# A change to a kernel

A Trainium2 kernel in Tile. Each change is traced through the code before it is run; then its result is given, and at the end why.

## The inputs

From the reference program:

~~~python
D_MODEL = 1024
BATCH = 1
SEQ = 256
DEPTH = 2
DEC_BATCH = 1
DEC_SEQ = 32
PAST_LEN = 128
CHUNK = 64
HEAD_DIM = 64
N_HEADS = D_MODEL // HEAD_DIM
HA = N_HEADS // 2
HB = N_HEADS - HA
HC = N_HEADS
A_PAST_CHUNKS = 8
A_PAST = A_PAST_CHUNKS * CHUNK
A_BAND = A_PAST + CHUNK
REL_CLIP = 128
N_REL = 2 * REL_CLIP + 1
Q_BLOCK = 128
N_MEM = 256
XA_HEADS = 4
XA_HEAD_DIM = D_MODEL // XA_HEADS
D_FF = -(-8 * D_MODEL // (3 * 256)) * 256
N_EVEN = (DEPTH + 1) // 2
N_ODD = DEPTH // 2
FORGET_BIAS = 2.0
RMS_EPS = 1e-6
NEG_INF = -1e30
kernel_name = 'hybrid_stream_encoder_step'
_drawn_inputs = setup_inputs
def setup_inputs(seed: int = 0) -> dict:
    key = jax.random.key(seed)
    ks = iter(jax.random.split(key, 32))
    def nrm(shape, scale=1.0):
        return scale * jax.random.normal(next(ks), shape, jnp.float32)
    a_rows = min(A_PAST, PAST_LEN)
    d_in = D_MODEL ** -0.5
    inp = {}
    inp['x_prompt'] = nrm((BATCH, SEQ, D_MODEL))
    inp['x_sample'] = nrm((DEC_BATCH, DEC_SEQ, D_MODEL))
    inp['cache_a_k'] = nrm((N_EVEN, DEC_BATCH, a_rows, HA, HEAD_DIM))
    inp['cache_a_v'] = nrm((N_EVEN, DEC_BATCH, a_rows, HA, HEAD_DIM))
    inp['cache_b_k'] = nrm((N_EVEN, DEC_BATCH, PAST_LEN, HB, HEAD_DIM))
    inp['cache_b_v'] = nrm((N_EVEN, DEC_BATCH, PAST_LEN, HB, HEAD_DIM))
    inp['cache_c_k'] = nrm((N_ODD, DEC_BATCH, PAST_LEN, HC, HEAD_DIM))
    inp['cache_c_v'] = nrm((N_ODD, DEC_BATCH, PAST_LEN, HC, HEAD_DIM))
    inp['cache_c_logf'] = jax.nn.log_sigmoid(FORGET_BIAS + nrm((N_ODD, DEC_BATCH, PAST_LEN, HC)))
    inp['cache_mem_k'] = nrm((DEPTH, DEC_BATCH, N_MEM, XA_HEADS, XA_HEAD_DIM))
    inp['cache_mem_v'] = nrm((DEPTH, DEC_BATCH, N_MEM, XA_HEADS, XA_HEAD_DIM))
    inp['mem_prompt'] = nrm((BATCH, N_MEM, D_MODEL))
    inp['w_in_ab'] = nrm((N_EVEN, D_MODEL, 3 * (HA + HB) * HEAD_DIM), d_in)
    inp['w_out_ab'] = nrm((N_EVEN, (HA + HB) * HEAD_DIM, D_MODEL), ((HA + HB) * HEAD_DIM) ** -0.5)
    inp['rel_bias_a'] = nrm((N_EVEN, N_REL, HA), 0.1)
    inp['w_in_c'] = nrm((N_ODD, D_MODEL, 3 * HC * HEAD_DIM + HC), d_in)
    inp['b_f_c'] = FORGET_BIAS + nrm((N_ODD, HC), 0.1)
    inp['w_out_c'] = nrm((N_ODD, HC * HEAD_DIM, D_MODEL), (HC * HEAD_DIM) ** -0.5)
    inp['g_mix'] = 1.0 + nrm((DEPTH, D_MODEL), 0.05)
    inp['g_xattn'] = 1.0 + nrm((DEPTH, D_MODEL), 0.05)
    inp['g_mem'] = 1.0 + nrm((DEPTH, D_MODEL), 0.05)
    inp['w_xq'] = nrm((DEPTH, D_MODEL, D_MODEL), d_in)
    inp['w_xk'] = nrm((DEPTH, D_MODEL, D_MODEL), d_in)
    inp['w_xv'] = nrm((DEPTH, D_MODEL, D_MODEL), d_in)
    inp['w_xo'] = nrm((DEPTH, D_MODEL, D_MODEL), d_in)
    inp['g_ffn'] = 1.0 + nrm((DEPTH, D_MODEL), 0.05)
    inp['w_gate'] = nrm((DEPTH, D_MODEL, D_FF), d_in)
    inp['w_up'] = nrm((DEPTH, D_MODEL, D_FF), d_in)
    inp['w_down'] = nrm((DEPTH, D_FF, D_MODEL), D_FF ** -0.5)
    inp['g_final'] = 1.0 + nrm((D_MODEL,), 0.05)
    return inp
def setup_inputs(seed=0):
    import zlib
    import numpy as np
    out = dict(_drawn_inputs(seed))
    spreads = {}
    factors = {'rel_bias_a': 5.102, 'g_xattn': 7.811}
    for name, (base, spread) in spreads.items():
        noise = np.random.default_rng([zlib.crc32(name.encode()), seed]).standard_normal(out[name].shape)
        drawn = base * np.exp(spread * noise) if base else spread * noise
        out[name] = __import__('jax').numpy.asarray(drawn.astype(out[name].dtype))
    for name, factor in factors.items():
        out[name] = (out[name] * factor).astype(out[name].dtype)
    return out
~~~

## The kernel

This version passes the check below. Parts that the changes do not touch are left out, as marked.

~~~python
from contextlib import ExitStack
import concourse.bass as bass
import concourse.tile as tile
from concourse import mybir
from concourse._compat import with_exitstack
from concourse.masks import make_identity
F32 = mybir.dt.float32
F32R = mybir.dt.float32r
I32 = mybir.dt.int32
BF16 = mybir.dt.bfloat16
AF = mybir.ActivationFunctionType
ALU = mybir.AluOpType
P = 128
NT = 288
NP = 256
NS = 32
# ... lines 17 to 21 left out
def encoder_step(ctx: ExitStack, tc: tile.TileContext, a):
    nc = tc.nc
    cst = ctx.enter_context(tc.tile_pool(name="cst", bufs=1))
    wp = ctx.enter_context(tc.tile_pool(name="wp", bufs=4))
    big = ctx.enter_context(tc.tile_pool(name="big", bufs=1))
    tk = ctx.enter_context(tc.tile_pool(name="tk", bufs=74))
    wk = ctx.enter_context(tc.tile_pool(name="wk", bufs=8))
# ... lines 29 to 31 left out
    V, S, G, T, DMA = nc.vector, nc.scalar, nc.gpsimd, nc.tensor, nc.sync
# ... lines 33 to 36 left out
    def tok(s, dt=F32):
        return tk.tile([P, NT], dt, tag="t", name=name(s))
# ... lines 39 to 44 left out
    def acc(s):
        return ps.tile([P, 512], F32, tag="pj", bufs=4, name=name(s))
    def att(s):
        return ps.tile([P, 512], F32, tag="at", bufs=4, name=name(s))
    def mm(out, lhsT, rhs, start=True, stop=True):
        return T.matmul(out, lhsT, rhs, start=start, stop=stop, skip_group_check=True)
# ... lines 51 to 55 left out
    first = [wp.tile([P, 1024], F32, tag="st", bufs=4, name=f"first{i}") for i in range(3)]
# ... lines 57 to 80 left out
    G.affine_select(out=ntri, in_=ntri, pattern=[[-1, P]], compare_op=ALU.is_ge, fill=0.0, base=0, channel_multiplier=1)
    ntrir = cst.tile([P, P], F32R, name="ntrir")
    nones = cst.tile([P, P], F32, name="nones")
    G.memset(nones, -1.0)
    tri1 = cst.tile([P, NP], F32, name="tri1")
    G.memset(tri1, 1.0)
    G.affine_select(out=tri1, in_=tri1, pattern=[[1, NP]], compare_op=ALU.is_ge, fill=0.0, base=0, channel_multiplier=-1)
    mdiag = cst.tile([P, P], BF16, name="mdiag")
    G.memset(mdiag, 0.0)
    G.affine_select(out=mdiag, in_=mdiag, pattern=[[1, P]], compare_op=ALU.is_gt, fill=NEG, base=0, channel_multiplier=-1)
    msamp = cst.tile([P, 64], BF16, name="msamp")
    G.memset(msamp, 0.0)
    G.affine_select(out=msamp, in_=msamp, pattern=[[0, 2], [1, NS]], compare_op=ALU.is_gt, fill=NEG, base=0, channel_multiplier=-1)
    odd = cst.tile([P, 2], F32, name="odd")
    G.memset(odd, 0.0)
    for h in range(4):
        G.memset(odd[32 * h:32 * h + 32, h % 2:h % 2 + 1], 1.0)
    G.tensor_copy(line[:, 0:128], line[:, 128:129].to_broadcast([8, 128]))
    G.dma_start(lined, line)
    warm = ps.tile([P, 512], F32, tag="at", bufs=4, name="warm")
    for i in range(32):
        warmed = T.matmul(warm[:, 0:P], identb, identb, start=i == 0, stop=i == 31)
    ident = cst.tile([P, P], F32, name="ident")
    fold = cst.tile([P, 2, 32], F32, name="fold")
    fold4 = cst.tile([P, 16], F32, name="fold4")
    def more_constants():
        by_head = ident.rearrange("p (j i q) -> p j i q", j=2, i=2)
# ... lines 108 to 127 left out
    def together(ins):
        tc.keep_in_program_order(ins)
# ... lines 130 to 132 left out
    def unit(src):
        st = wp.tile([P, 1024], F32, tag="st", bufs=4, name=name("st"))
        loads.append(DMA.dma_start(st, src).ins)
        w = unit_tiles()
        split_weights(st, w, hold=True)
        return w
    def mm3(out, w, blk, h, k, start, stop):
        b = slice(blk * P, blk * P + P)
        first = mm(out, w[0][:, b], h[0][k], start, False)
        mm(out, w[0][:, b], h[1][k], False, False)
        mm(out, w[1][:, b], h[0][k], False, stop)
        return first
    def project(src, h, n=NT, begun=None, few=False):
        w, p = begun or (unit(src), acc("pj"))
        for k in range(BEGIN if begun else 0, KT):
            i = mm3(p[:, :n], w, k, h, k, k == 0, k == KT - 1)
            if k == 0:
                began.append(i.ins)
# ... lines 151 to 154 left out
    def begin(srcs, cur):
        out = []
        for src in srcs:
            w, p = unit(src), acc("pj")
            for k in range(BEGIN):
                mm3(p[:, :NT], w, k, cur.h, k, k == 0, False)
                if out and k == 2:
                    cur.scale()
            out.append((w, p))
        return out
    active = []
    fine, quiet = [False], [False]
    units = [0]
    def wait(n):
        u = units[0] + n
        yield 1
        while units[0] < u:
            yield 1
    def tick(n=1):
# ... lines 174 to 176 left out
        for g in list(active):
            if next(g, 0) == 0:
                active.remove(g)
    def store(dst, t):
        G.dma_start(dst, t)
    def start(g):
        next(g)
        active.append(g)
    def finish():
        while active:
            tick()
    class Norm:
        def __init__(self, n=NT, hurry=False):
            self.n, self.acc, self.parts, self.hurry = n, [None, None], 0, hurry
            self.tiles = [0, 128] + ([n - 128] if n > 256 else [])
        def add(self, xb, eng=None):
            q = tok("sq")
            S.activation(q[:, :self.n], xb[:, :self.n], AF.Square)
            self.parts += 1
            eng = eng or (V if self.parts == KT else G)
            i = int(self.parts == KT and self.hurry)
            if self.acc[i] is None:
                self.acc[i] = q
                return
            s = tok("ssq")
            b, c = self.acc[i][:, :self.n], q[:, :self.n]
# ... lines 203 to 206 left out
            self.acc[i] = s
        def rsqrt(self, v, y, t, out):
            V.tensor_scalar(y.bitcast(I32), v.bitcast(I32), -0.5, 1595932665.0, op0=ALU.mult, op1=ALU.add)
            V.tensor_tensor(t, y, y, ALU.mult)
            V.scalar_tensor_tensor(t, t, -0.375 * 0.703952253, v, op0=ALU.mult, op1=ALU.mult)
            V.scalar_tensor_tensor(y, t, 0.375 * 0.703952253 * 2.38924456, y, op0=ALU.add, op1=ALU.mult)
            V.tensor_tensor(t, y, y, ALU.mult)
            V.scalar_tensor_tensor(t, t, 64.0 / 9.0, v, op0=ALU.mult, op1=ALU.mult)
            V.scalar_tensor_tensor(t, t, -10.0 / 3.0, t, op0=ALU.add, op1=ALU.mult)
            self.last = V.scalar_tensor_tensor(out, t, 5.0, y, op0=ALU.add, op1=ALU.mult)
        def wide(self):
            hi, lo = split(self.acc[0], tok("qh", F32R), tok("ql", F32R), V)
# ... lines 219 to 221 left out
            r = big.tile([P, NT], F32, tag="rstd", bufs=2, name=name("rstd"))
            self.rsqrt(p, tok("y"), tok("nt"), r)
            return r
        def columns(self, between=None):
            p, tiles = att("nrm"), self.tiles
            for part in self.acc:
                if part is not None:
                    for i, t in enumerate(tiles):
                        strips = [slice(0, P)] if i < 2 or not self.hurry else [slice(NS * q, NS * q + NS) for q in range(4)]
                        for b in strips:
                            w = part[:, t:t + 128] if len(strips) == 1 else part[:, NP:NT]
                            self.summed = mm(p[b, 2 * i:2 * i + 2], w, mean1, part is self.acc[0] and i == 0, False)
# ... lines 234 to 239 left out
    def split_scaled(xb, g, n=NT, act=False):
        hi, lo = tok("hh", F32R), tok("hl", F32R)
        if act:
            S.activation(hi[:, :n], xb[:, :n], AF.Copy, scale=g)
        else:
            V.tensor_scalar(hi[:, :n], xb[:, :n], g, None, op0=ALU.mult)
        V.scalar_tensor_tensor(lo[:, :n], xb[:, :n], g, hi[:, :n].bitcast(F32), op0=ALU.mult, op1=ALU.subtract)
        return hi, lo
    class Next:
        def __init__(self, gi):
            self.gi, self.norm, self.h, self.waiting = gi, Norm(hurry=gi == 8), ([], []), []
        def block(self, m, start=False):
            g = gain[:, self.gi * KT + m:self.gi * KT + m + 1]
            if self.gi < 8:
                hi, lo = split_scaled(x[m], g, act=True)
                self.h[0].append(hi)
                self.h[1].append(lo)
            else:
                t = tok("xg")
                V.tensor_scalar(t, x[m], g, None, op0=ALU.mult)
                self.h[0].append(t)
# ... lines 261 to 264 left out
        def first_scale(self):
            y = self.norm.columns()
            yield 1
            yield 1
            p = att("nr")
            for i, t in enumerate(self.norm.tiles):
                a0 = 256 if i == 2 else t
                mm(p[:, a0:t + 128], y[:, 2 * i:2 * i + 1].to_broadcast([P, P]), ident[:, a0 - t:P], i == 0, True)
            self.r = big.tile([P, NT], F32, tag="rstd", bufs=2, name=name("rstd"))
            r = S.copy(self.r, p[:, :NT])
            done = [f() for f in self.waiting]
            self.waiting = None
            behind.append(self.norm.last.ins)
            yield 1
            behind.extend([r.ins, done[-1].ins])
        def then(self, f):
            if self.waiting is None:
                f()
            else:
                self.waiting.append(f)
    EARLY = 3
    BEGIN = 6
    def out_project(wsrc, o, nxt, late):
        early = [k for k in range(KT) if k not in late]
        ws, pp = [], []
        for m in range(EARLY):
            ws.append(unit(wsrc[m]))
            pp.append(acc("op"))
            for k in early:
                mm3(pp[m][:, :NT], ws[m], k, o, k, k == early[0], False)
            tick(0.5 if fine[0] else 1)
        finish()
        for m in range(KT):
            if m < EARLY:
                w, p, ks = ws[m], pp[m], late
            else:
                w, p, ks = unit(wsrc[m]), acc("op"), early + late
            for k in ks:
                mm3(p[:, :NT], w, k, o, k, k == early[0], k == late[-1])
            V.tensor_tensor(x[m], x[m], p[:, :NT], ALU.add)
            nxt.block(m)
    def split(t, hi, lo, eng=G):
        S.copy(hi, t)
        eng.tensor_tensor(lo, t, hi.bitcast(F32), ALU.subtract)
        return hi, lo
# ... lines 310 to 316 left out
    def v_natural(v):
        p = acc("vt")
        T.transpose(p[:, 0:128], v[:, 0:128], ident)
        T.transpose(p[:, 128:256], v[:, 128:256], ident)
        T.transpose(p[0:NS, 256:384], v[:, 256:288], ident)
        vn = wk.tile([P, 384], F32, tag="vn", bufs=5, name=name("vn"))
        S.copy(vn[:, 0:256], p[:, 0:256])
        S.copy(vn[0:NS, 256:384], p[0:NS, 256:384])
        return vn
    def softmax(s, cols, bias, out, at=None):
        n, rows = len(cols), out.shape[0]
        st = small("st")[0:rows]
        for i, (c0, c1) in enumerate(cols):
            mx, sm = st[:, i:i + 1], st[:, n + i:n + i + 1]
            if bias is None:
                V.tensor_reduce(mx, s[:, c0:c1], axis=mybir.AxisListType.X, op=ALU.max, negate=True)
                S.activation(out[:, c0:c1], s[:, c0:c1], AF.Exp, bias=mx, accum_out=sm)
            else:
                b0 = at[i] if at else c0
                V.tensor_tensor_reduce(out=out[:, c0:c1], in0=s[:, c0:c1], in1=bias[:, b0:b0 + c1 - c0], scale=-1.0, scalar=3e38,
                                       op0=ALU.add, op1=ALU.min, accum_out=mx)
                S.activation(out[:, c0:c1], out[:, c0:c1], AF.Exp, bias=mx, scale=-1.0, accum_out=sm)
        V.reciprocal(st[:, 2 * n:3 * n], st[:, n:2 * n])
        for i, (c0, c1) in enumerate(cols):
            last = V.tensor_scalar(out[:, c0:c1], out[:, c0:c1], st[:, 2 * n + i:2 * n + i + 1], None, op0=ALU.mult)
        return last
# ... lines 343 to 349 stand in the diff
            s = att("sc")
            mm(s[:, 0:128], q0[r], k[r, 0:128])
            mm(s[:, 128:384], q1[r], k[r, 0:256])
# ... lines 353 to 358 stand in the diff
            not_before(T.transpose(t[:, 0:128], e[hd][:, 0:128], ident), last.ins)
            T.transpose(t[:, 128:256], e[hd][:, 128:256], ident)
            T.transpose(t[:, 256:384], e[hd][:, 256:384], ident)
            w.append(work("pt"))
            if falling:
# ... lines 364 to 367 left out
        yield from wait(1)
        prompt_pv(w, vn, oh, ol)
    def prompt_pv(w, vn, oh, ol):
        po = att("po")
        for hd in range(2):
            r = slice(64 * hd, 64 * hd + 64)
# ... lines 374 to 380 stand in the diff
            q = qs[j][r, 0:32] if falling else qs[j][r, 256:288]
            mm(s[pr, 0:128], q, ck[j][r])
# ... lines 383 to 389 stand in the diff
        w = work("pts")
        wq, tq = (u[:, 0:256].rearrange("p (h q) -> p h q", q=NS)[:, :, ::-1 if falling and u is t else 1] for u in (w, t))
# ... lines 392 to 399 stand in the diff
            c, n = at(j, hd)
            mm(po[32 * h:32 * h + 32, 0:64], w[:, c:c + 32], cv[j][:, 64 * hd:64 * hd + 64], True, False)
        for h in range(4):
            j, hd = h // 2, h % 2
            c, n = at(j, hd)
            mm(po[32 * h:32 * h + 32, 0:64], w[0:NS, n:n + 32], vns[j][0:NS, 256 + 64 * hd:320 + 64 * hd], False, True)
# ... lines 406 to 412 stand in the diff
            split_o(pt[:, 32 * j:32 * j + 32], o[0][j][:, 256:288], o[1][j][:, 256:288])
    def stick_logs(zs):
        ab = work2("ab")
        c = 0
        for z, n, _ in zs:
# ... lines 418 to 420 left out
        S.activation(ab[:, :c], ab[:, :c], AF.Ln, bias=1.0)
        c = 0
        for z, n, _ in zs:
# ... lines 424 to 439 left out
    def stick_prompt(q, k, v, vns, j, oh, ol):
        vn = vns[j] = v_natural(v)
        zz = [att("zb") for _ in range(2)]
        for k0, q0, c0, c1 in ((0, 0, 0, 256), (128, 128, 256, 384)):
            for hd in range(2):
                r = slice(64 * hd, 64 * hd + 64)
# ... lines 446 to 448 left out
        zs = [(z, 384, (128, 256, 256, 384)) for z in zz]
        sp = stick_logs(zs)
        parts = split(sp, work2("sh", F32R), work2("sl", F32R), V)
        yield 1
        yield 1
# ... lines 454 to 462 stand in the diff
            for z, r in zip(zz, rr):
                mm(z[:, 32 * j:32 * j + 32], ck[j][r], qs[j][r, 256:288], j == 0, False)
        for z in zz:
            mm(z[:, 64:128], identb, msamp, False, False)
        for j in range(2):
            for z, r in zip(zz, rr):
                mm(z[0:NS, 64 + 32 * j:96 + 32 * j], ks[j][r, 256:288], qs[j][r, 256:288], False, False)
        zs = [(z, 128, (0, 64, 64, 128)) for z in zz]
# ... lines 471 to 479 stand in the diff
        if ahead:
            not_before(i, loads[-ahead])
        return t
    memn = Norm(NP)
# ... lines 484 to 490 stand in the diff
            mm(p[:, 128 * i:128 * i + 128], y[:, 2 * i:2 * i + 1].to_broadcast([P, P]), ident, i == 0, True)
        S.copy(memrow, p[:, :NP])
    class Memory:
        def __init__(self, layer):
            self.l, self.k, self.v, self.h, self.i = layer, [], {}, ([], []), 0
        def prepare(self):
            if self.l == 0:
                yield 1
            for c in range(2):
# ... lines 500 to 503 left out
                for b in range(4):
                    k = 4 * c + b
                    m = st[:, NP * b:NP * b + NP]
                    hi, lo = split_scaled(m, gain[:, (4 + self.l) * KT + k:(4 + self.l) * KT + k + 1], NP)
                    self.h[0].append(hi[:, 0:NP])
                    self.h[1].append(lo[:, 0:NP])
                    if self.l == 0:
# ... lines 511 to 516 stand in the diff
        def step(self):
            i, l = self.i, self.l
# ... lines 519 to 552 stand in the diff
        begun = begin([a["w_xq"][layer, f] for f in range(2)], cur)
        def project_q(hd):
            for f in range(2):
                p = project(a["w_xq"][layer, 2 * hd + f], cur.h, begun=begun[f] if hd == 0 else None)
                cur.then(lambda b=2 * hd + f, p=p: evac(b, p))
        def room(s, i):
            if i < 10:
                return wk.tile([P, NP], F32R, tag=("vn", "bi")[i % 2], bufs=5, name=name(s))
            if i % 2 == 0:
                room.pair = wk.tile([P, 2 * NP], F32R, tag="w2", bufs=4, name=name(s))
            return room.pair[:, (i % 2) * NP:(i % 2) * NP + NP]
        def evac(b, p):
            t = tok("xq")
            V.scalar_tensor_tensor(t, p[:, :NT], 1.0 / 16.0, cur.r, op0=ALU.mult, op1=ALU.mult)
            q.append(split(t[:, 0:NP], room("qh", 2 * b), room("ql", 2 * b + 1), V))
            qs.append(t)
        def head(hd):
            yield 1
            s = att("xs")
            for t in range(2):
                for f in range(2):
                    mm3s(s[:, 256 * t:256 * t + 256], q[2 * hd + f], slice(128 * t, 128 * t + 128), memory.k[2 * hd + f], slice(0, NP), f == 0, f == 1)
            e = work("xe")
            softmax(s, [(0, 256), (256, 512)], None, e)
            yield from wait(1)
            tt = att("xt")
# ... lines 579 to 585 stand in the diff
            yield from wait(1)
            po = att("xo")
            for f in range(2):
                for kt in range(2):
                    mm3s(po[:, 256 * f:256 * f + 256], memory.v[kt, hd], slice(128 * f, 128 * f + 128), w, slice(256 * kt, 256 * kt + 256), kt == 0, kt == 1)
            for f in range(2):
                split_o(po[:, 256 * f:256 * f + 256], o[0][2 * hd + f][:, 0:256], o[1][2 * hd + f][:, 0:256])
        def sample(g):
            ck = [cache(a["cmk"][layer, 2 * g + i]) for i in range(2)]
# ... lines 595 to 604 stand in the diff
            tt = att("xst")
            T.transpose(tt[:, 0:64], e[0:64, 0:128], ident[0:64, 0:64])
            T.transpose(tt[:, 64:128], e[0:64, 128:256], ident[0:64, 0:64])
            w = work("xsw")
            V.tensor_copy(w[:, 0:128], tt[:, 0:128])
            yield from wait(1)
            po = att("xso")
            strips = [(i, f, slice(64 * i + 32 * f, 64 * i + 32 * f + 32)) for i in range(2) for f in range(2)]
            for kt in range(2):
                for i, f, b in strips:
                    mm(po[b, 0:128], w[:, 64 * kt + 32 * i:64 * kt + 32 * i + 32],
# ... lines 616 to 622 stand in the diff
                m = 4 * g + 2 * i + f
                split_o(pt[:, b], o[0][m][:, 256:288], o[1][m][:, 256:288])
        for hd in range(4):
            fine[0] = hd == 3
# ... lines 627 to 633 stand in the diff
    def hidden(s, i):
        if i < 26:
            return tok(s, F32R)
        i -= 26
        if i < 8:
            return wk.tile([P, NT], F32R, tag="w", name=name(s))
        if i < 12:
            return wk.tile([P, NT], F32R, tag="ca", bufs=4, name=name(s))
        if i % 2 == 0:
            hidden.pair = wk.tile([P, 2 * NT], F32R, tag="w2", bufs=4, name=name(s))
        return hidden.pair[:, (i % 2) * NT:(i % 2) * NT + NT]
    def ffn(layer, cur, nxt, ahead):
        h = ([], [])
        def gate_up(b, pg, pu):
            gs, sg, us = tok("gs"), tok("sg"), tok("us")
            V.tensor_tensor(gs, pg[:, :NT], cur.r, ALU.mult)
            S.activation(sg, gs, AF.Sigmoid)
            V.tensor_tensor(us, pu[:, :NT], cur.r, ALU.mult)
            G.tensor_tensor(gs, gs, sg, ALU.mult)
            V.tensor_tensor(us, us, gs, ALU.mult)
            hi, lo = hidden("fh", 2 * b), hidden("fl", 2 * b + 1)
            S.copy(hi, us)
            G.tensor_tensor(lo, us, hi.bitcast(F32), ALU.subtract)
            h[0].append(hi)
            h[1].append(lo)
        begun = begin([a["w_gate"][layer, 0], a["w_up"][layer, 0]], cur)
        for b in range(FB):
# ... lines 661 to 663 left out
            if b == FB - 5 and ahead:
                active.append(ahead.prepare())
        finish()
        p, w = None, None
        for i in range(KT * FB):
            m, k = i // FB, i % FB
            if i % 8 == 0:
                w = unit(a["w_down"][layer, i // 8])
            if k == 0:
                p = acc("dn")
            mm3(p[:, :NT], w, i % 8, h, k, k == 0, k == FB - 1)
            if k == FB - 1:
                V.tensor_tensor(x[m], x[m], p[:, :NT], ALU.add)
                nxt.block(m)
    def evac_q(cur, p, falling=False):
        t = tok("q")
        out = t[:, ::-1] if falling else t
        cur.then(lambda: V.scalar_tensor_tensor(out, p[:, :NT], 0.125, cur.r, op0=ALU.mult, op1=ALU.mult))
        return t
    def evac_kv(cur, p, dst):
        t = tok("kv")
        def go():
            i = V.tensor_tensor(t, p[:, :NT], cur.r, ALU.mult)
            store(dst, t)
# ... lines 688 to 690 left out
    def rel_prompt(h):
        t = tok("bi")
        G.memset(t[64:128, 192:256], NEG)
        for p, n in ((0, 256), (64, 192)):
            G.dma_start(t[p:p + 64, 0:n], bass.AP(tensor=lined.tensor, offset=lined.offset + 384 * h + p + 1, ap=[[1, 64], [1, n]]))
        return t
    def rel_sample(g):
        t = wk.tile([P, 384], F32, tag="bi", bufs=5, name=name("bs"))
        G.dma_start(t[:, 0:160], bass.AP(tensor=lined.tensor, offset=lined.offset + 384 * 4 * g + 97, ap=[[384, 4], [1, NS], [1, 160]]))
        return t
    def mix_ab(cur, nxt, memory, w0):
        o = ([tok("oh", F32R) for _ in range(KT)], [tok("ol", F32R) for _ in range(KT)])
        qs, ks, vs, vns = {}, {}, {}, {}
        w = a["w_ab"]
        biases = {}
        def side_by_side():
            p = [att("pj"), acc("pj"), acc("pj")]
            with tc.issue_after(warmed.ins):
                for k in range(KT):
                    for u in range(3):
                        b = 3 * k + u
                        i = mm3(p[u][:, :NT], w0[b // 8], b % 8, cur.h, k, k == 0, k == KT - 1)
                        if k in (0, 5, 7) and u == 2:
                            began.append(i.ins)
# ... lines 715 to 717 left out
        def proj(j, few):
# ... lines 719 to 723 left out
            qs[j] = evac_q(cur, next(p), j < 4)
            ks[j] = evac_kv(cur, next(p), a["kv0"][kv])
# ... lines 726 to 730 left out
        def attention(j):
            args = (qs[j], ks[j], vs[j], vns, j)
            if j < 4:
                return attend_prompt(*args, biases.pop(j), o[0][j], o[1][j], (128, 0), True)
            return stick_prompt(*args, o[0][j], o[1][j])
        def attend(j):
            return later(attention(j), j == 0)
        def sample(g):
            two = (2 * g, 2 * g + 1)
            ck, cv = cached(g, lambda i: (a["cab"][2 * i], a["cab"][2 * i + 1]), 1 if g == 0 else 6)
            args = ([qs[j] for j in two], [ks[j] for j in two], two, vns, ck, cv)
# ... lines 742 to 751 stand in the diff
        if g % 2 == 0:
            cached.kv = [cache(t, ahead) for t in src(g // 2)]
        jj = [(2 * g) % 4, (2 * g + 1) % 4]
        return [[t[:, 128 * j:128 * j + 128] for j in jj] for t in cached.kv]
    def pairs(proj, attend, sample, memory, steps):
        for j in range(8):
            few = j > 0 if memory.l else 1 < j < 4
            proj(j, few)
            if j == 1 and memory.l == 0:
                active.append(memory.prepare())
            if j == 0:
                memory.steps(steps[j])
            active.append(attend(j))
            if j % 2 == 1:
                active.append(sample(j // 2))
            if j > 0:
                quiet[0] = few and j < 7
                memory.steps(steps[j])
                quiet[0] = False
    def later(g, n):
        for _ in range(n):
            yield 1
        yield from g
    def gate(cur, p, res, lf, bf):
        H = 16
        zt = tok("gz")
        V.tensor_tensor(zt, p[:, :NT], cur.r, ALU.mult)
        V.tensor_scalar(zt, zt, bf, None, op0=ALU.add)
        yield 1
# ... lines 781 to 783 left out
        mm(t[0:NS, 32:48], zt[:, 256:288], fold4)
        five = tok("gate")
        z, e, u, l, f = (five[:, 48 * i:48 * i + 48] for i in range(5))
        G.memset(z, 0.0)
        V.tensor_copy(z[:, 0:32], t[:, 0:32])
        V.tensor_copy(z[0:NS, 32:48], t[0:NS, 32:48])
        S.activation(e, z, AF.Abs)
        S.activation(e, e, AF.Exp, scale=-1.0)
        V.tensor_scalar(u, e, 1.0, None, op0=ALU.add)
        S.activation(l, u, AF.Ln)
        V.tensor_scalar(f, u, 1.0, None, op0=ALU.is_equal)
        V.scalar_tensor_tensor(u, u, -1.0, f, op0=ALU.add, op1=ALU.add)
        V.reciprocal(u, u)
        V.tensor_tensor(l, l, u, ALU.mult)
        V.tensor_tensor(l, l, f, ALU.add)
        V.tensor_tensor(l, l, e, ALU.mult)
        V.scalar_tensor_tensor(lf[:, 0:48], z, 0.0, l, op0=ALU.min, op1=ALU.subtract)
        G.dma_start(a["lf"][0:256].rearrange("(t p) h -> p t h", p=P), lf[:, 0:32].rearrange("p (t h) -> p t h", h=H))
        G.dma_start(a["lf"][256:288], lf[0:NS, 32:48])
        yield from wait(5)
# ... lines 804 to 806 left out
        rows = tok("gr")
# ... lines 808 to 812 left out
        mm(cs[0:H, 128:160], lf[0:NS, 32:48], tri1[0:NS, 0:NS], False, True)
        srow = tok("gw")
# ... lines 815 to 826 left out
    G.memset(bf, 0.0)
    wg = cst.tile([P, KT, 32], F32, name="wg")
    mnew = cst.tile([P, NS], F32, name="mnew")
    def gate_inputs():
        for t, src in ((lf[:, 48:64], a["clf"]), (bf[0:16], a["b_f"]), (wg, a["w_g"])):
            not_before(DMA.dma_start(t, src), loads[-1])
        G.tensor_tensor(wg, wg, gain[:, KT:2 * KT].unsqueeze(2).to_broadcast([P, KT, 32]), ALU.mult)
        G.memset(mnew, 0.0)
        for h in range(4):
            m = mnew[32 * h:32 * h + 32]
            G.affine_select(out=m, in_=m, pattern=[[-1, NS]], compare_op=ALU.is_ge, fill=NEG, base=0, channel_multiplier=1)
    def mix_c(cur, nxt, memory, w0):
        o = ([tok("oh", F32R) for _ in range(KT)], [tok("ol", F32R) for _ in range(KT)])
# ... lines 840 to 843 left out
        for k in range(KT):
            mm(p[32 * (k % 4):32 * (k % 4) + 32, :NT], wg[:, k], x[k], k < 4, k >= 4)
        cur.then(lambda: start(gate(cur, p, cum, lf, bf)))
        qs, ks, vs, vns = {}, {}, {}, {}
        def proj(j, few):
            qs[j] = evac_q(cur, project(w[j], cur.h, begun=begun[0] if j == 0 else None))
            ks[j] = evac_kv(cur, project(w[8 + j], cur.h, begun=begun[1] if j == 0 else None, few=few), a["kv1"][j])
            vs[j] = evac_kv(cur, project(w[16 + j], cur.h), a["kv1"][8 + j])
        def attend(j):
            cp, sp, col = cum
            ck = work("ck")
            DMA.dma_start(ck, bass.AP(tensor=cp.tensor, offset=cp.offset + 512 * j, ap=[[0, P], [1, 512]]))
            bias = []
            for i in range(2):
                h = 2 * j + i
                t = wk.tile([P, 384], F32, tag="bi", bufs=5, name=name("bc"))
                G.tensor_tensor(t[:, 0:128], col[:, h:h + 1].to_broadcast([P, 128]), ck[:, 256 * i:256 * i + 128], ALU.subtract)
                G.tensor_tensor(t[:, 128:384], col[:, 16 + h:17 + h].to_broadcast([P, 256]), ck[:, 256 * i:256 * i + 256], ALU.subtract)
                for c in (0, 256):
                    G.affine_select(out=t[:, c:c + 128], in_=t[:, c:c + 128], pattern=[[-1, 128]], compare_op=ALU.is_ge,
                                    fill=NEG, base=0, channel_multiplier=1)
                bias.append(t)
            return later(attend_prompt(qs[j], ks[j], vs[j], vns, j, bias, o[0][j], o[1][j]), j == 0)
        def sample(g):
            two = (2 * g, 2 * g + 1)
            cp, sp, col = cum
            ck, cv = cached(g, lambda i: (a["cck"][i], a["ccv"][i]))
            t = wk.tile([P, 384], F32, tag="bi", bufs=5, name=name("bcs"))
            cq = small("cq")
            off = sp.offset + 160 * 4 * g
            DMA.dma_start(t[:, 0:160], bass.AP(tensor=sp.tensor, offset=off, ap=[[160, 4], [0, NS], [1, 160]]))
# ... lines 875 to 884 stand in the diff
    parts = iter([(0, 0, 384), (0, 384, 768), (0, 768, 1024), (1, 0, 512), (1, 512, 1024), (2, 0, 512), (2, 512, 1024)])
    for m in range(KT):
        cur.block(m, start=True)
        for i, c0, c1 in [p for _, p in zip(range((1, 1, 2, 0, 1, 1, 1, 0)[m]), parts)]:
            split_weights(first[i], w0[i], c0, c1)
# ... lines 890 to 893 left out
    S.activation(ident, warm[:, 0:P], AF.Copy, scale=1.0 / 32.0)
# ... lines 895 to 900 left out
        cur, nxt = nxt, Next(6 + layer)
        cross(layer, cur, memories[layer], nxt)
        cur, nxt = nxt, Next(1 if layer == 0 else 8)
        ffn(layer, cur, nxt, memories[1] if layer == 0 else None)
        cur = nxt
    banks = [[acc("yt"), acc("yt")], [acc("yt"), acc("yt")]]
# ... lines 907 to 916 stand in the diff
    y = cur.norm.columns(turn_early)
    for t in range(3):
        for m in range(2 if t == 0 else 0, KT):
            not_before(turn(t, m), cur.norm.summed.ins)
    out = [wp.tile([P, 1024], F32, tag="st", bufs=4, name=name("yo")) for _ in range(3)]
    def read(eng, t, c0, c1):
        src, scale = (banks[t][c0 // 512] if t < 2 else strips), y[:, 2 * t:2 * t + 1]
        b = slice(c0 % 512, c0 % 512 + c1 - c0)
        if eng is V:
            V.tensor_scalar(out[t][:, c0:c1], src[:, b], scale, None, op0=ALU.mult)
# ... lines 927 to 936 left out
    DMA.dma_start(a["y"][2 * P:NT].rearrange("q (s c) -> s q c", s=4), out[2][:, 0:256])
_OUTS = {
    "y": (288, 1024), "kv0": (16, 128, 288), "kv1": (16, 128, 288), "lf": (288, 16),
    "mkT": (2, 8, 128, 256), "mv": (2, 2, 128, 1024),
}
def _pack(inputs):
    import numpy as np
    g = {k: np.asarray(v) for k, v in inputs.items()}
    def units(w):
        n = w.shape[1] // 128
        return w.reshape(8, 128, n, 128).transpose(2, 1, 0, 3).reshape(n, 128, 1024)
    def feats(t):
        n = t.shape[0]
        return t.T.reshape(8, 128, n).transpose(1, 0, 2).reshape(128, 8 * n)
    def keysT(c):
        n = c.shape[1] // 8
        return c.reshape(128, n, 4, 128).transpose(1, 3, 2, 0).reshape(n, 128, 512)
    def vals(c):
        return c.reshape(128, -1, 512).transpose(1, 0, 2)
    x = np.concatenate([g["x_prompt"][0], g["x_sample"][0]], axis=0)
    gains = np.stack([g["g_mix"][0], g["g_mix"][1], g["g_xattn"][0], g["g_xattn"][1], g["g_mem"][0], g["g_mem"][1],
                      g["g_ffn"][0], g["g_ffn"][1], g["g_final"]])
    gains = gains.reshape(9, 8, 128).transpose(2, 0, 1).reshape(128, 72)
    w_ab = units(g["w_in_ab"][0])
    w_g = np.pad(g["w_in_c"][0][:, 3072:], ((0, 0), (0, 16)))
    cab = [keysT(g["cache_a_k"][0, 0])[0], vals(g["cache_a_v"][0, 0])[0],
           keysT(g["cache_b_k"][0, 0])[0], vals(g["cache_b_v"][0, 0])[0]]
    out = {
        "xT": np.concatenate([gains, feats(x)], axis=1), "memT": feats(g["mem_prompt"][0]),
        "w_ab": w_ab, "w_first": w_ab[[0, 4, 8]].reshape(3, 128, 8, 128).transpose(1, 2, 0, 3).reshape(128, 3, 1024).transpose(1, 0, 2), "w_oab": units(g["w_out_ab"][0]),
# ... lines 967 to 973 stand in the diff
        "cmk": g["cache_mem_k"][:, 0].reshape(2, 256, 4, 2, 128).transpose(0, 2, 4, 3, 1).reshape(2, 4, 128, 512),
        "cmv": g["cache_mem_v"][:, 0].reshape(2, 2, 128, 4, 256).transpose(0, 3, 2, 1, 4).reshape(2, 4, 128, 512),
        "clf": g["cache_c_logf"][0, 0], "rel": g["rel_bias_a"][0].T[:, ::-1], "b_f": g["b_f_c"][0].reshape(16, 1),
    }
    return {k: np.ascontiguousarray(v) for k, v in out.items()}
def kernel(**inputs):
    import numpy as np
    import concourse.bacc as bacc
    from concourse.bass_utils import run_bass_kernel_spmd
# ... lines 983 to 990 left out
    def heads(blocks, t0, t1):
        n = blocks.shape[0]
        return np.ascontiguousarray(blocks.reshape(n * 128, 288)[:, t0:t1].T).reshape(1, 1, t1 - t0, 2 * n, 64)
# ... lines 994 to 997 left out
    mk = np.ascontiguousarray(r["mkT"].reshape(2, 1024, 256).transpose(0, 2, 1)).reshape(2, 1, 256, 4, 256)
    mv = r["mv"].reshape(2, 1, 256, 4, 256)
    return (y[None, :256], y[None, 256:],
            *[heads(b, 0, 256) for b in parts], lf[None, None, :256], mk, mv,
            *[heads(b, 256, 288) for b in parts], lf[None, None, 256:])
~~~

## The check

Each version is built for the chip and then run in the instruction-level simulator with its race detector on. The run must end, and the outputs must be finite and agree with the reference within bounds. A version can fail by a data race, a semaphore race, a deadlock, NaN or inf, wrong values, a read of memory that it has not written, or a refusal by the build. The simulator fills memory that was never written with NaN and refuses most reads of bytes that still belong to an earlier tile. Tile gives a tile its slot at its first write; tiles of one tag take their slots in the order in which the code first writes them, while other ready work may be reordered; a deadlock over slots is found when the kernel is built.

## Change 1, to the kernel above

~~~diff
--- before.py
+++ after.py
@@ -343,7 +343,6 @@
     QT = [(0, 128), (128, 384)]
     def attend_prompt(q, k, v, vns, j, bias, oh, ol, at=None, falling=False):
         q0, q1 = (q[:, 160:288], q[:, 32:160]) if falling else (q[:, 0:128], q[:, 128:256])
-        vn = vns[j] = v_natural(v)
         e = []
         for hd in range(2):
             r = slice(64 * hd, 64 * hd + 64)
@@ -353,6 +352,7 @@
             e.append(work("e"))
             last = softmax(s, QT, bias[hd], e[hd], at)
         yield from wait(2)
+        vn = vns[j] = v_natural(v)
         w = []
         for hd in range(2):
             t = att("tp")
@@ -374,7 +374,7 @@
             mm(po[r, 0:256], vn[:, 64 * hd:64 * hd + 64], w[hd][:, 0:256], True, False)
             mm(po[r, 128:256], vn[:, 128 + 64 * hd:192 + 64 * hd], w[hd][:, 256:384], False, True)
         split_o(po[:, 0:256], oh[:, 0:256], ol[:, 0:256])
-    def attend_sample(qs, ks, two, vns, ck, cv, bias, o, falling=False):
+    def attend_sample(qs, ks, two, vns, ck, cv, bias, o, falling=False, pauses=(2, 1)):
         s = att("ss")
         for h in range(4):
             j, r, pr = h // 2, slice(64 * (h % 2), 64 * (h % 2) + 64), slice(32 * h, 32 * h + 32)
@@ -383,7 +383,7 @@
             mm(s[pr, 128:160], q, ks[j][r, 256:288])
         e = work("es")
         softmax(s, [(0, 160)], bias, e)
-        yield from wait(2)
+        yield from wait(pauses[0])
         t = att("ts")
         T.transpose(t[:, 0:128], e[:, 0:128], ident)
         T.transpose(t[0:NS, 128:256], e[:, 128:160], ident)
@@ -392,8 +392,8 @@
         V.tensor_copy(wq[:, 0:4], tq[:, 0:4])
         V.tensor_copy(wq[0:NS, 4:8], tq[0:NS, 4:8])
         yield 1
-        yield from sample_pv(w, lambda j, hd: (64 * j + 32 * hd, 128 + 64 * j + 32 * hd), [vns[j] for j in two], cv, o)
-    def sample_pv(w, at, vns, cv, o):
+        yield from sample_pv(w, lambda j, hd: (64 * j + 32 * hd, 128 + 64 * j + 32 * hd), [vns[j] for j in two], cv, o, pauses[1])
+    def sample_pv(w, at, vns, cv, o, pause=1):
         po = att("os")
         for h in range(4):
             j, hd = h // 2, h % 2
@@ -406,7 +406,7 @@
         t = wk.tile([P, 2, 64], F32, tag="so", bufs=2, name=name("so"))
         for hd in range(2):
             V.tensor_scalar(t[:, hd], po[:, 0:64], odd[:, hd:hd + 1], None, op0=ALU.mult)
-        yield 1
+        yield from wait(pause)
         pt = att("ot")
         mm(pt[:, 0:64], t.rearrange("p i d -> p (i d)"), fold.rearrange("p j q -> p (j q)"))
         for j in range(2):
@@ -454,9 +454,9 @@
         yield 1
         w = stick_weights(zs, sp, parts)
         yield 1
+        yield 1
         prompt_pv([w[:, 0:384], w[:, 384:768]], vn, oh, ol)
-    def stick_sample(qs, ks, two, vns, ck, cv, o):
-        yield 1
+    def stick_sample(qs, ks, two, vns, ck, cv, o, pause):
         zz = [att("zs") for _ in range(2)]
         rr = [slice(64 * hd, 64 * hd + 64) for hd in range(2)]
         for j in range(2):
@@ -471,9 +471,11 @@
         sp = stick_logs(zs)
         yield 1
         yield 1
+        yield 1
         w = stick_weights(zs, sp)
         yield 1
-        yield from sample_pv(w, lambda j, hd: (128 * hd + 32 * j, 128 * hd + 64 + 32 * j), [vns[j] for j in two], cv, o)
+        yield 1
+        yield from sample_pv(w, lambda j, hd: (128 * hd + 32 * j, 128 * hd + 64 + 32 * j), [vns[j] for j in two], cv, o, pause)
     def cache(src, ahead=None):
         t = wk.tile([P, 512], F32, tag="ca", bufs=4, name=name("ca"))
         i = DMA.dma_start(t, src)
@@ -484,7 +486,9 @@
     memrow = cst.tile([P, NP], F32, name="memrow")
     memcol = cst.tile([P, 2], F32, name="memcol")
     def mem_scales():
+        yield 1
         y = memn.columns()
+        yield 1
         V.tensor_copy(memcol, y.rearrange("p (t two) -> p t two", two=2)[:, :, 0])
         p = att("nr")
         for i in range(2):
@@ -511,6 +515,8 @@
                         memn.add(m)
                     if self.l or b % 2:
                         yield 1
+            if self.l == 0:
+                yield from mem_scales()
         def steps(self, n):
             for _ in range(n):
                 self.step()
@@ -519,34 +525,38 @@
             self.i += 1
             if i < 8:
                 p = project(a["w_xk"][l, i], self.h, NP)
-                if i == 0 and l == 0:
-                    mem_scales()
                 t = tok("mk")
                 V.tensor_tensor(t[:, 0:NP], p[:, 0:NP], memrow, ALU.mult)
                 store(a["mkT"][l, i], t[:, 0:NP])
                 self.k.append(split(t[:, 0:NP], tok("kh", F32R)[:, 0:NP], tok("kl", F32R)[:, 0:NP]))
             else:
-                hd, half = (i - 8) // 2, (i - 8) % 2
-                if half == 0:
-                    self.p = acc("mv")
-                w = unit(a["w_xv"][l, hd, half])
-                for c in range(4):
-                    k = 4 * half + c
-                    b = slice(c * 256, c * 256 + 256)
+                i -= 8
+                heads, n, u, last = (2, 2, i, 3) if i < 4 else (1, 4, i % 2, 1)
+                if u == 0:
+                    self.p = [acc("mv") for _ in range(heads)]
+                w = unit(a["w_xv"][l, i])
+                m = 256 * heads
+                for c in range(n):
+                    k = n * u + c
+                    b = slice(c * m, c * m + m)
                     for t in range(2):
-                        d, tb = self.p[:, 256 * t:256 * t + 256], slice(128 * t, 128 * t + 128)
-                        mm(d, self.h[0][k][:, tb], w[0][:, b], k == 0 and t == 0, False)
+                        d, tb = self.p[t][:, 0:m] if heads == 2 else self.p[0][:, 256 * t:256 * t + 256], slice(128 * t, 128 * t + 128)
+                        first = k == 0 and (heads == 2 or t == 0)
+                        mm(d, self.h[0][k][:, tb], w[0][:, b], first, False)
                         mm(d, self.h[0][k][:, tb], w[1][:, b], False, False)
                         mm(d, self.h[1][k][:, tb], w[0][:, b], False, k == KT - 1)
                     if c == 1 and fine[0]:
                         tick(0.5)
                 tick(0.5 if fine[0] else 1)
-                if half == 1:
-                    for t in range(2):
-                        v = tok("mv")
-                        V.tensor_scalar(v[:, 0:NP], self.p[:, 256 * t:256 * t + 256], memcol[:, t:t + 1], None, op0=ALU.mult)
-                        store(a["mv"][l, t, :, hd * 256:hd * 256 + 256], v[:, 0:NP])
-                        self.v[t, hd] = split(v[:, 0:NP], tok("vh", F32R)[:, 0:NP], tok("vl", F32R)[:, 0:NP], V if hd == 3 else G)
+                if u == last:
+                    for hd in range(heads):
+                        for t in range(2):
+                            d = self.p[t][:, 256 * hd:256 * hd + 256] if heads == 2 else self.p[0][:, 256 * t:256 * t + 256]
+                            f = hd if heads == 2 else i // 2
+                            v = tok("mv")
+                            V.tensor_scalar(v[:, 0:NP], d, memcol[:, t:t + 1], None, op0=ALU.mult)
+                            store(a["mv"][l, t, :, f * 256:f * 256 + 256], v[:, 0:NP])
+                            self.v[t, f] = split(v[:, 0:NP], tok("vh", F32R)[:, 0:NP], tok("vl", F32R)[:, 0:NP], V if f == 3 else G)
     def cross(layer, cur, memory, nxt):
         o = ([tok("oh", F32R) for _ in range(KT)], [tok("ol", F32R) for _ in range(KT)])
         q, qs = [], []
@@ -579,7 +589,7 @@
             for kt in range(2):
                 for t in (1, 0):
                     i = T.transpose(tt[:, 256 * kt + 128 * t:256 * kt + 128 * t + 128], e[:, 256 * t + 128 * kt:256 * t + 128 * kt + 128], ident)
-                    if kt or not t:
+                    if hd < 3 or kt or not t:
                         together(i)
             w = [wk.tile([P, 512], F32R, tag="w", name=name("xw")) for _ in range(2)]
             split_o(tt, w[0], w[1])
@@ -595,10 +605,11 @@
             cv = [cache(a["cmv"][layer, 2 * g + i]) for i in range(2)]
             return attend(g, ck, cv)
         def attend(g, ck, cv):
+            yield from wait(0.5 * g)
             s = att("xss")
             for i in range(2):
                 for f in range(2):
-                    together(mm(s[32 * i:32 * i + 32, 0:256], qs[4 * g + 2 * i + f][:, 256:288], ck[i][:, 256 * f:256 * f + 256], f == 0, f == 1))
+                    mm(s[32 * i:32 * i + 32, 0:256], qs[4 * g + 2 * i + f][:, 256:288], ck[i][:, 256 * f:256 * f + 256], f == 0, f == 1)
             e = work("xse")
             softmax(s[0:64], [(0, 256)], None, e[0:64])
             yield from wait(1)
@@ -616,7 +627,7 @@
                        cv[i][:, 256 * kt + 128 * f:256 * kt + 128 * f + 128], kt == 0, kt == 1)
             t = work("xsn")
             V.tensor_copy(t[:, 0:128], po[:, 0:128])
-            yield from wait(1)
+            yield from wait(1 - 0.5 * g)
             pt = att("xsp")
             T.transpose(pt[:, 0:128], t[:, 0:128], ident)
             for i, f, b in strips:
@@ -627,7 +638,7 @@
             project_q(hd)
             active.append(head(hd))
             if hd % 2 == 1:
-                active.append(sample(hd // 2))
+                active.insert(0, sample(hd // 2))
         memory.steps(2)
         out_project(a["w_xo"][layer], o, nxt, [4, 5, 6, 7])
         fine[0] = False
@@ -742,10 +753,10 @@
             oo = ([o[0][j] for j in two], [o[1][j] for j in two])
             if g < 2:
                 bias = rel_sample(g)
-                yield 1
-                yield from attend_sample(*args, bias, oo, True)
+                yield from wait(1 + g)
+                yield from attend_sample(*args, bias, oo, True, ((2, 2), (1, 2))[g])
             else:
-                yield from stick_sample(*args, oo)
+                yield from stick_sample(*args, oo, (3, 1)[g - 2])
         pairs(proj, attend, sample, memory, (0, 0, 0, 0, 2, 2, 2, 8))
         out_project(a["w_oab"], o, nxt, [6, 7])
     def cached(g, src, ahead=None):
@@ -875,10 +886,10 @@
             DMA.dma_start(cq[:, 0:1], bass.AP(tensor=sp.tensor, offset=off + 128, ap=[[160, 4], [1, NS], [1, 1]]))
             G.tensor_tensor(t[:, 0:160], cq[:, 0:1].to_broadcast([P, 160]), t[:, 0:160], ALU.subtract)
             G.tensor_tensor(t[:, 128:160], t[:, 128:160], mnew, ALU.add)
-            yield 1
+            yield from wait(1 + g // 3)
             oo = ([o[0][j] for j in two], [o[1][j] for j in two])
-            yield from attend_sample([qs[j] for j in two], [ks[j] for j in two], two, vns, ck, cv, t, oo)
-        pairs(proj, attend, sample, memory, (4, 1, 1, 1, 1, 1, 1, 4))
+            yield from attend_sample([qs[j] for j in two], [ks[j] for j in two], two, vns, ck, cv, t, oo, pauses=(2 - g // 3, 1))
+        pairs(proj, attend, sample, memory, (4, 2, 1, 1, 0, 0, 0, 6))
         out_project(a["w_oc"], o, nxt, [6, 7])
     cur = Next(0)
     w0 = [unit_tiles() for _ in first]
@@ -907,10 +918,9 @@
     strips = att("yt")
     def turn(t, m):
         if t < 2:
-            out = banks[t][m // 4][:, P * (m % 4):P * (m % 4) + P]
-        else:
-            out = strips[NS * (m // 2):NS * (m // 2) + NS, P * (m % 2):P * (m % 2) + P]
-        return mm(out, cur.h[0][m][:, P * t:min(P * t + P, NT)], ident)
+            return T.transpose(banks[t][m // 4][:, P * (m % 4):P * (m % 4) + P], cur.h[0][m][:, P * t:P * t + P], ident)
+        out = strips[NS * (m // 2):NS * (m // 2) + NS, P * (m % 2):P * (m % 2) + P]
+        return mm(out, cur.h[0][m][:, P * t:NT], ident)
     def turn_early():
         for m in range(2):
             turn(0, m)
@@ -967,7 +977,9 @@
         "w_c": units(g["w_in_c"][0][:, :3072]), "w_g": w_g.reshape(8, 128, 32).transpose(1, 0, 2).reshape(128, 256), "w_oc": units(g["w_out_c"][0]),
         "w_xq": np.stack([units(w) for w in g["w_xq"]]), "w_xk": np.stack([units(w) for w in g["w_xk"]]),
         "w_xo": np.stack([units(w) for w in g["w_xo"]]),
-        "w_xv": g["w_xv"].reshape(2, 2, 4, 128, 4, 256).transpose(0, 4, 1, 3, 2, 5).reshape(2, 4, 2, 128, 1024),
+        "w_xv": np.concatenate([
+            g["w_xv"][:, :, :512].reshape(2, 4, 2, 128, 512).transpose(0, 1, 3, 2, 4).reshape(2, 4, 128, 1024),
+            g["w_xv"][:, :, 512:].reshape(2, 2, 4, 128, 2, 256).transpose(0, 4, 1, 3, 2, 5).reshape(2, 4, 128, 1024)], axis=1),
         "w_gate": np.stack([units(w) for w in g["w_gate"]]), "w_up": np.stack([units(w) for w in g["w_up"]]),
         "w_down": g["w_down"].reshape(2, 22, 128, 8, 128).transpose(0, 2, 3, 1, 4).reshape(2, 128, 22, 1024).transpose(0, 2, 1, 3),
         "cab": np.stack(cab), "cck": keysT(g["cache_c_k"][0, 0]), "ccv": vals(g["cache_c_v"][0, 0]),
~~~

### Trace

**Step 1. The hunks, in order.**
- `attend_prompt`: `vn = vns[j] = v_natural(v)` moves behind `wait(2)`. Touches PSUM tag "pj", SBUF tag "vn" (5) and dict `vns`.
- `attend_sample`, `sample_pv`: pauses become parameters. Touches tags "at", "so", "w".
- `stick_prompt`: one more yield before the PV. `stick_sample`: the first yield goes, two are added.
- `mem_scales` becomes a generator run at the end of layer 0's `prepare`. Touches `memrow`, `memcol`, tag "at".
- `Memory.step`: the V part takes two heads at once for four units, holding two "pj" banks; `w_xv` gets a new layout.
- `cross`: `together` is widened for heads 0 to 2 and dropped on sample scores; `wait(0.5 * g)`; `insert(0, ...)`.
- `mix_ab`, `mix_c`: new pauses; step counts of `mix_c` change.
- `turn`: `T.transpose` replaces `mm` for t < 2.
- `_pack`: `w_xv` is repacked.

**Step 2. Is `vns[j]` set before a sample reads it?** `sample_pv(..., [vns[j] for j in two], ...)` evaluates the list when reached. In `pairs`, `active.append(attend(j))` comes before `active.append(sample(j // 2))`, so both first run on one tick, at unit T. The prompt's `wait(2)` ends at T+2, where `vns` is set. `mix_ab`, g=0: `wait(1)`, then `wait(2)`, then `yield 1`, so later than T+3. g=1: 2+1 and a yield. `mix_c`, g=3: `wait(2)`, `wait(1)`, a yield. Even partner j=0, delayed by `later`, began a pair earlier. The stick prompts still call `v_natural` on their first resume, ahead of the sample. The key is always present.

**Step 3. Does the later `v_natural` collide on "pj"?** The tag has four banks. `out_project` holds `EARLY = 3` while ticking, which leaves one for "vt". In `mix_c`, j=7 runs six unquiet steps first, and `v_natural` needs about three of them. Those steps hold two "mv" banks, so two remain, and "vt" is released by two `S.copy` that depend on no "mv" tile. No cycle appears.

**Step 4. Stick timing and the "at" and "w2" tags.** Between `attend(5)` and `attend(6)` lie two steps and three projections, about five ticks. Prompt at t1: `zz` takes two "at". Sample at t1, now without its delay: two more, which makes four. The prompt's weights run at t3 and free its pair; the sample's weights run at t4; prompt PV is at t5 and sample PV at t6. Is any other "at" tile needed from t1 to t3? `sample(1)` ends with "ot" about two ticks earlier and `attend(4)` ends one tick earlier. In the old order the four were already live from t2 to t3. For "w2" (4), the prompt's `ab`, `sh`, `sl` and the sample's `ab` make four at t1. At t4 the prompt's weights and the sample's two tiles are fewer. The body of `stick_weights` is left out, but its live set at t3 matches the old one. Nothing grows past the tag.

**Step 5. Is `memrow` written before the first K step?** Layer 0's `prepare` yields once, then twice per `c` (odd `b`), so all eight blocks are done on resume 5. Resume 6 reaches the first yield of `mem_scales`, resume 7 calls `columns`, and resume 8 writes `memcol` and `memrow`. `prepare` is appended after `proj(1)`; the first step comes after `proj(4)`, because the counts are `(0, 0, 0, 0, 2, ...)`. Nine projections lie between, and step 0's own `project` precedes `V.tensor_tensor(t[:, 0:NP], p[:, 0:NP], memrow, ALU.mult)`. At one tick each that is ten. Pairs 2 and 3 have `few` set, whose effect stands in lines left out; if it removes one tick per pair, eight remain, just enough. If it removed more, `memrow` would be read unwritten. The printed lines do not show that. This stays the thinnest margin.

**Step 6. V steps by number.** Steps of `mix_ab` sum to 14, those of `mix_c` to 4+2+1+1+6 = 14, and `cross` adds 2, so 16. V unit 0: heads 2, n 2, u 0, two banks taken, k = 0, 1, m = 512. Unit 3: k = 6, 7, and `u == last` evacuates heads 0 and 1. Unit 4: heads 1, n 4, u 0. Unit 5: k = 4..7, f = 2. Unit 7: f = 3. Output `self.p[t][:, 0:512]` is 2048 bytes, exactly one bank, within the limit that the Trainium skill's PSUM page gives for a matmul. On `first`: with two heads each t has its own bank and starts at k = 0; with one head only t = 0 starts, so the second half finds cleared bits and overwrites, the idiom that page allows. Only the last two V units fall in `cross`, and `self.p` is fresh at unit 6.

**Step 7. The packed layout.** First half: rows 1024 = (4 u, 2 c, 128), columns 512, transposed to (u, p, c, 512); `slice(c * 512, ...)` and k = 2u + c match. Second half: (half, c, p, head, 256) becomes (head, half, p, c, 256), flattened to index 2·head + half; units 4 to 7 match i//2 and i%2. Each `a["w_xv"][l, i]` is 128 by 1024. How DRAM shapes are declared is left out.

**Step 8. `cross`.** `sample(0)` is appended after hd = 1. Its first tick yields, the second does the scores at U+2, transposes come at U+3 and PV at U+4, the last tick of hd = 3. Then `sample(1)` issues four loads on "ca" (4), whose old readers are already in the program. The two final steps pass U+5, so `o` blocks 0 to 3 are written before `out_project` reads them early. `sample(1)` feeds the late blocks 4 to 7, behind `finish()`. Head 3 reads `memory.v[kt, 3]` at its third stage, three units after it was appended, while `steps(2)` sets it after two.

**Step 9. `together` and `tk`.** The dropped calls only free an order; the two f matmuls write the same bytes and stay ordered as dependent accesses. The added calls follow program order, in which slots are granted too. For "t" (74), `mix_c` completes K by j=3 but makes no V before j=7, where `cur.h` has had its last projection, so its peak is below the old one.

**Step 10. `turn`.** `T.transpose(out, in, ident)` has an F32 input, F32 `ident` and F32 PSUM output, as in `v_natural`. The t = 2 case keeps `mm` with columns 256 to 288. The return value feeds `not_before`, as other transposes do.

**Step 11. Weighing.** No fault is shown on the printed lines. The riskiest access is the read of `memrow` in K step 0, closed by the resume count of step 5, with a reservation for the unseen effect of `few`; a failure there would be an unwritten read. Slot deadlock is second. The forecast is a pass.

Verdict before the run: it passes the check (chance of passing: 75 in 100).

### Result

The version passed the check.

## Why change 1 passed

A near version read memory that it had not written, or went out of bounds:

~~~text
RuntimeError: Attempt to read data for sbuf tensor memrow_172 (id: 28) accessed memory that's uninitialized
~~~

From that version to this one:

~~~diff
--- before.py
+++ after.py
@@ -487,5 +487,4 @@
     memcol = cst.tile([P, 2], F32, name="memcol")
     def mem_scales():
-        yield 1
         yield 1
         y = memn.columns()
~~~

The tightest place is the first K step of layer 0, which reads `memrow` in `V.tensor_tensor(t[:, 0:NP], p[:, 0:NP], memrow, ALU.mult)`. The old `if i == 0 and l == 0: mem_scales()` stood just before that read. Now `yield from mem_scales()` runs at the end of `prepare`, so only a count of ticks puts the writing `S.copy(memrow, p[:, :NP])` ahead of it.

Deciding rule, from the code: a generator in `active` writes its instructions only as `tick` resumes it, and a read written before its producer has nothing to depend on. Resumes 1 to 5 cover the opening `yield 1` and eight blocks, two per yield. Resume 6 ends at the first `yield 1` in `mem_scales`, 7 calls `memn.columns()`, and 8 writes `memcol` and `memrow`.

The near version has a second `yield 1` before `columns`, so the write comes on resume 9, and its run stopped on uninitialized `memrow_172`. The message names no instruction; the reader is likely K step 0. At one resume per tick, the two runs fit exactly eight resumes before the read. That fits nine projections plus the step's own, less one for each pair with `1 < j < 4`, though the ticks in `project` are left out.

The trace in hindsight. Step 5 decided it: the write on resume 8, ten ticks at most, and "eight remain, just enough" if `few` removes one tick in each of two pairs. The near version's failure with one yield more agrees with that conditional count, so the doubt about `few` is settled for this order of code: no slack remained.

Step 4 miscounted. Three yields stand between `parts = split(...)` and `stick_weights` in `stick_prompt`. The prompt's weights therefore run at t4, together with the sample's, and its PV at t6, not at t3 and t5. On the step's own count of five ticks between pairs, `attend(4)` then ends on t1 itself, not one tick earlier, and the four "at" tiles of the pair stay live until t4. The pass shows that this did not deadlock. Step 8 says that `sample(0)` is appended, but the change puts it at the front with `active.insert(0, sample(hd // 2))`. Step 5 rested on left-out tick lines and said so. Step 8's unit counts also need the left-out ticks of `project`, step 4 needs the body of `stick_weights`, and step 9's peak on tag "t" was judged without a full count. The pass shows no slot deadlock or missing key in this build; the chip was not run.

To carry over. When a write is moved from just before its reader into a generator advanced by ticks, count the resumes up to the write against the fewest ticks before the first read, including any flag that suppresses ticks; one extra yield can leave the read unwritten.
